# A change to a kernel

A Trainium2 kernel in Tile. Each change is traced through the code before it is run; then its result is given, and at the end why.

## The inputs

From the reference program:

~~~python
D_MODEL = 1024
BATCH = 1
SEQ = 1024
DEPTH = 1
D_MIX = D_MODEL
D_CONV = D_MIX // 2
CONV_GROUPS = 8
D_GLA = D_MIX - D_CONV
GLA_HEADS = 4
HEAD_V = D_GLA // GLA_HEADS
HEAD_K = HEAD_V // 2
D_GLA_K = GLA_HEADS * HEAD_K
GATE_RANK = 16
GATE_NORMALIZER = 16.0
CHUNK = 64
D_FF = 2816
CONV_WIDTH = 3
EPS = 1e-6
SPLIT_SIZES = (D_CONV, D_CONV, D_CONV,
               D_GLA_K, D_GLA_K, D_GLA, D_GLA,
               GATE_RANK, GATE_RANK)
D_IN = sum(SPLIT_SIZES)
kernel_name = "hybrid_shortconv_gla_convffn_encoder"
_drawn_inputs = setup_inputs
def setup_inputs(seed: int = 0) -> dict:
    key = jax.random.key(seed)
    ks = jax.random.split(key, 20)
    f32 = jnp.float32
    nrm = lambda k, shape, scale: jax.random.normal(k, shape, f32) * scale
    gain = lambda k, shape: 1.0 + 0.05 * jax.random.normal(k, shape, f32)
    return {
        "x": jax.random.normal(ks[0], (BATCH, SEQ, D_MODEL), f32),
        "norm_mix_pre": gain(ks[1], (DEPTH, D_MODEL)),
        "norm_mix_post": gain(ks[2], (DEPTH, D_MODEL)),
        "norm_ffn_pre": gain(ks[3], (DEPTH, D_MODEL)),
        "norm_ffn_post": gain(ks[4], (DEPTH, D_MODEL)),
        "w_in": nrm(ks[5], (DEPTH, D_MODEL, D_IN), D_MODEL ** -0.5),
        "conv_a": nrm(ks[6], (DEPTH, CONV_WIDTH, D_CONV), CONV_WIDTH ** -0.5),
        "gate_up_fwd": nrm(ks[7], (DEPTH, GATE_RANK, D_GLA_K), GATE_RANK ** -0.5),
        "gate_bias_fwd": nrm(ks[8], (DEPTH, D_GLA_K), 0.1),
        "gate_up_bwd": nrm(ks[9], (DEPTH, GATE_RANK, D_GLA_K), GATE_RANK ** -0.5),
        "gate_bias_bwd": nrm(ks[10], (DEPTH, D_GLA_K), 0.1),
        "gla_head_norm": gain(ks[11], (DEPTH, HEAD_V)),
        "w_out": nrm(ks[12], (DEPTH, D_MIX, D_MODEL), D_MIX ** -0.5),
        "w_up": nrm(ks[13], (DEPTH, D_MODEL, 2 * D_FF), D_MODEL ** -0.5),
        "conv_ffn": nrm(ks[14], (DEPTH, CONV_WIDTH, 2 * D_FF), CONV_WIDTH ** -0.5),
        "w_down": nrm(ks[15], (DEPTH, D_FF, D_MODEL), D_FF ** -0.5),
    }
def setup_inputs(seed=0):
    import zlib
    import numpy as np
    out = dict(_drawn_inputs(seed))
    spreads = {}
    factors = {'gate_bias_fwd': 4.621, 'gate_bias_bwd': 4.306}
    for name, (base, spread) in spreads.items():
        noise = np.random.default_rng([zlib.crc32(name.encode()), seed]).standard_normal(out[name].shape)
        drawn = base * np.exp(spread * noise) if base else spread * noise
        out[name] = jnp.asarray(drawn.astype(out[name].dtype))
    for name, factor in factors.items():
        out[name] = (out[name] * factor).astype(out[name].dtype)
    return out
~~~

## The kernel

This version passes the check below. Parts that the changes do not touch are left out, as marked.

~~~python
from contextlib import ExitStack
import concourse.bass as bass
import concourse.tile as tile
from concourse import mybir
from concourse.masks import make_identity
from concourse._compat import with_exitstack
F32 = mybir.dt.float32
F32R = mybir.dt.float32r
I32 = mybir.dt.int32
AF = mybir.ActivationFunctionType
ALU = mybir.AluOpType
PSUM = bass.MemoryType.PSUM
DRAM = bass.MemoryType.DRAM
P = 128
D = 1024
L = 1024
KT = D // P
NT = L // P
HALF = 512
HEADS = 4
DK = 64
DV = 128
CH = 64
NC = L // CH
RANK = 16
FF = 2816
NFC = FF // P
EPS = 1e-6
O_GB, O_GC, O_GV, O_Q, O_K, O_V, O_GO, O_LR = 0, 512, 1024, 1536, 1792, 2048, 2560, 3072
VR = 544
VH = VR // 2
NQ = NFC // 2
# ... lines 33 to 53 left out
):
# ... lines 55 to 59 left out
    w_up = w_up[0].rearrange("(k p) n -> p k n", p=P)
    w_down = w_down[0]
    cpool = ctx.enter_context(tc.tile_pool(name="cpool", bufs=1))
    actp = ctx.enter_context(tc.tile_pool(name="actp", bufs=4))
    ypool = ctx.enter_context(tc.tile_pool(name="ypool", bufs=8))
    wpool = ctx.enter_context(tc.tile_pool(name="wpool", bufs=6))
    rawp = ctx.enter_context(tc.tile_pool(name="rawp", bufs=3))
    psp = ctx.enter_context(tc.tile_pool(name="psp", bufs=4, space=PSUM))
    dramp = ctx.enter_context(tc.tile_pool(name="dramp", bufs=8, space=DRAM))
    def ps_tile(name):
        return psp.tile([P, 1024], F32, tag="ps", name=name)
    def act_tile(name):
        return actp.tile([P, KT, HALF], F32R, tag="act", name=name)
    ident = cpool.tile([P, P], F32, tag="ident", name="ident")
    make_identity(nc, ident)
    eps = cpool.tile([P, 1], F32, tag="eps", name="eps")
    nc.vector.memset(eps, EPS)
    small = ctx.enter_context(tc.tile_pool(name="small", bufs=4))
    pinned = [False]
    def keep(ins):
        return tc.keep_in_program_order(ins) if pinned[0] else ins
    def rstd_of(ss, width, rest=None):
        n = ss.shape[1]
        v = small.tile([P, n], F32, tag=f"rv{n}", name="rv")
        a = small.tile([P, n], F32, tag=f"rs{n}", name="rs")
        t = small.tile([P, n], F32, tag=f"rt{n}", name="rt")
# ... lines 86 to 97 left out
    def gain_tile(pool, g, name, bufs):
        t = pool.tile([P, D], F32, tag=name, name=name, bufs=bufs)
        nc.sync.dma_start(out=t, in_=g[0:1, :].broadcast_to([P, D]))
        return t
    def split_weight(raw, shape, name, pool=None, tag="w"):
        pool = pool or wpool
        hi = pool.tile(shape, F32R, tag=tag, name=name + "h")
        lo = pool.tile(shape, F32R, tag=tag, name=name + "l")
        nc.scalar.copy(hi, raw)
        nc.vector.tensor_sub(lo, raw, hi.bitcast(F32))
        return hi, lo
    def load_cols(pieces, name):
        n = sum(w for _, _, w in pieces)
        raw = rawp.tile([P, KT, n], F32, tag="raw", name=name + "r")
        o = 0
        for src, c0, w in pieces:
            nc.sync.dma_start(out=raw[:, :, o : o + w], in_=src[:, :, c0 : c0 + w])
            o += w
        return split_weight(raw, [P, KT, n], name)
    def act_table(name):
        tc.keep_in_program_order(nc.scalar.preload_act_table_set(name))
    def feature_chunk_halves(w, act, name, apart=False):
        wh, wl = w
        ps = ps_tile(name)
# ... lines 122 to 134 left out
    def feature_chunk(w, act, name):
        wh, wl = w
        ps = ps_tile(name)
        o = [ps[:, hf * HALF : (hf + 1) * HALF] for hf in range(2)]
        for k in range(KT):
            for a, wt in ((0, wh), (1, wh), (0, wl)):
                for hf in range(2):
                    nc.tensor.matmul(o[hf], wt[:, k, :], act[hf][a][:, k, :], start=(k == 0 and wt is wh and a == 0),
                                     stop=(k == KT - 1 and wt is wl))
            if between:
                between.pop(0)()
        return ps
    def transpose_steps(h, act, t, name, parts=1):
        hi, lo = act[t // 4]
        sl = slice((t % 4) * P, (t % 4 + 1) * P)
# ... lines 150 to 162 left out
    def transpose_split(h, act, t, name, parts=1):
        for _ in transpose_steps(h, act, t, name, parts):
            pass
    hT = [(act_tile(f"hTh{i}"), act_tile(f"hTl{i}")) for i in range(2)]
    mix = ExitStack()
    gp = mix.enter_context(tc.tile_pool(name="gp", bufs=1))
    V = [gp.tile([P, HEADS * DV], F32, tag=f"V{t}", name=f"V{t}") for t in range(NT)]
    lrT = gp.tile([96, L], F32R, tag="lrT", name="lrT")
    NPB = 21
    prm = cpool.tile([P, P + NPB], F32, tag="prm", name="prm")
    act_table("natural_log_exp_and_others")
    with ExitStack() as n1:
        np_ = n1.enter_context(tc.tile_pool(name="np", bufs=2))
        xts = [np_.tile([P, D], F32, tag="x", name=f"x{t}", bufs=4) for t in range(NT)]
        lr96 = np_.tile([P, NT, 96], F32R, tag="lr96", name="lr96", bufs=1)
        def load_x(t):
            nc.sync.dma_start(out=xts[t], in_=x[t * P : (t + 1) * P, :])
        def load_vr(i):
            pool = rawp if i < 3 else np_
            raw = pool.tile([P, 2, VR], F32, tag="raw", name=f"vr{i}r", bufs=3 if i < 3 else 1)
            nc.sync.dma_start(out=raw[:, :, 0:512], in_=w_in[:, 2 * i : 2 * i + 2, O_V : O_V + 512])
            nc.sync.dma_start(out=raw[:, :, 512:VR], in_=w_in[:, 2 * i : 2 * i + 2, O_LR : O_LR + 32])
            return raw
# ... lines 186 to 193 left out
        def vr_tiles(i):
            pool = wpool if i < 3 else np_
            return [pool.tile([P, 2, VR], F32R, tag="w", name=f"vr{i}{c}") for c in "hl"]
        vrw = [vr_tiles(i) for i in range(4)]
        def split_hi(i):
            keep(nc.scalar.copy(vrw[i][0], vraw[i]))
        def split_lo(i):
            keep(nc.vector.tensor_sub(vrw[i][1], vraw[i], vrw[i][0].bitcast(F32)))
        def norm_stats(t):
            hs[t] = h = np_.tile([P, D], F32, tag="h", name=f"h{t}")
            ss = small.tile([P, 1], F32, tag="ss", name=f"ss{t}")
            keep(nc.scalar.activation(h, xts[t], AF.Square, accum_out=ss))
            return rstd_of(ss, D)
        def norm_scale(t, rs, parts=1):
            for i in range(parts):
                r = slice(i * D // parts, (i + 1) * D // parts)
                keep(nc.vector.scalar_tensor_tensor(hs[t][:, r], xts[t][:, r], rs[:, 0:1], g1[:, r],
                                                    op0=ALU.mult, op1=ALU.mult))
# ... lines 212 to 230 left out
        def take(it, n):
            for _ in range(n):
                next(it, None)
# ... lines 234 to 270 left out
        stk = np_.tile([P, 2, P], F32, tag="stk", name="stk", bufs=1)
# ... lines 272 to 286 left out
    def ffn_tap(t, r):
        return prm[:, t * 44 + r : t * 44 + r + 1]
    def conv_tap(t, r):
        return prm[:, 132 + t * 4 + r : 132 + t * 4 + r + 1]
    g_head = prm[:, 144:145]
    def gate_bias(h):
        return prm[:, 145 + h : 146 + h]
    up_raw = gp.tile([32, HEADS, P], F32, tag="upraw", name="upraw")
    up96 = gp.tile([96, HEADS, P], F32R, tag="up96", name="up96")
# ... lines 296 to 301 left out
    mask = gp.tile([P, 2, CH], I32, tag="mask", name="mask")
    rst = gp.tile([P, NC, CH], F32, tag="rst", name="rst")
    rstv = rst.rearrange("p c i -> p (c i)")
    Am = gp.tile([P, 2, HALF], F32, tag="Am", name="Am")
# ... lines 306 to 318 left out
    mp = mix.enter_context(tc.tile_pool(name="mp", bufs=1))
    def unit(tag, name, dt=F32, bufs=1):
        return mp.tile([P, L], dt, tag=tag, name=name, bufs=bufs)
    yT = [None] * KT
    def gla_head(h):
# ... lines 324 to 345 left out
        cl = small.tile([P, NC], F32, tag="cl", name=f"cl{h}")
        dec = small.tile([P, NC], F32, tag="dec", name=f"dec{h}")
# ... lines 348 to 366 left out
        A = mp.tile([P, HALF], F32, tag="A", name=f"A{h}")
        S = mp.tile([P, NC, DV], F32, tag="S", name=f"S{h}")
        nc.gpsimd.memset(S[0:DK, 0, :], 0.0)
        nc.gpsimd.memset(S[DK:P, NC - 1, :], 0.0)
        tiles = {}
        def scores(i):
# ... lines 373 to 375 left out
            for c in range(4 * i, 4 * i + 4):
                r = slice((c % 2) * CH, (c % 2 + 1) * CH)
                tk = slice(c * CH, (c + 1) * CH)
                for d in range(2):
                    dr = slice(d * DK, (d + 1) * DK)
                    o0 = d * HALF + (c // 2) * CH
                    nc.tensor.matmul(sc[r, o0 : o0 + CH], kin[dr, tk], qd[dr, tk], start=True, stop=True)
            if i == 3:
                for d in range(2):
# ... lines 385 to 389 left out
        def states(i):
            b = i // 2
            if i % 2 == 0:
                tiles["kv"] = ps_tile(f"kv{h}_{b}")
            kv = tiles["kv"]
            for c8 in range(4 * (i % 2), 4 * (i % 2) + 4):
                t = b * 4 + c8 // 2
                par = c8 % 2
                r = slice(par * CH, (par + 1) * CH)
                o0 = par * HALF + (c8 // 2) * DV
                nc.tensor.matmul(kv[:, o0 : o0 + DV], koT[r, t * P : (t + 1) * P], V[t][r, h * DV : (h + 1) * DV],
                                 start=True, stop=True)
            if i % 2 == 0:
                return
            kvv = kv.rearrange("p (a i d) -> p a i d", a=2, d=DV)
            for par in range(2):
                lo_c = b * 8 + par
                n = 4 if lo_c + 6 + 1 <= NC - 1 else 3
                nc.scalar.copy(S[0:DK, lo_c + 1 : lo_c + 1 + 2 * n - 1 : 2, :], kvv[0:DK, par, 0:n, :])
                i0 = 1 if lo_c == 0 else 0
                c0 = lo_c + 2 * i0
                n = 4 - i0
                nc.scalar.copy(S[DK:P, c0 - 1 : c0 - 1 + 2 * n - 1 : 2, :], kvv[DK:P, par, i0:4, :])
            if b == 1:
                scan()
        def step_f(c):
            nc.vector.scalar_tensor_tensor(S[0:DK, c + 1, :], S[0:DK, c, :], dec[0:DK, c : c + 1], S[0:DK, c + 1, :],
                                           op0=ALU.mult, op1=ALU.add)
        def step_b(c):
            nc.vector.scalar_tensor_tensor(S[DK:P, c - 1, :], S[DK:P, c, :], dec[DK:P, c : c + 1], S[DK:P, c - 1, :],
                                           op0=ALU.mult, op1=ALU.add)
        def scan():
            for c in range(1, 8):
                step_f(c)
            for i in range(8, 15):
                step_b(NC + 6 - i)
                step_f(i)
            for c in range(7, 0, -1):
                step_b(c)
        for step, i in ((scores, 0), (states, 0), (states, 1), (states, 2), (states, 3), (scores, 1), (scores, 2), (scores, 3)):
            between.append(lambda step=step, i=i: step(i))
        yield
        po = ps_tile(f"po{h}")
        for c in range(NC):
            par = c % 2
            r = slice(par * CH, (par + 1) * CH)
            t = c // 2
            o = po[r, t * DV : (t + 1) * DV]
            nc.tensor.matmul(o, qd[:, c * CH : (c + 1) * CH], S[:, c, :], start=True, stop=False)
            nc.tensor.matmul(o, A[r, t * CH : (t + 1) * CH], V[t][r, h * DV : (h + 1) * DV], start=False, stop=True)
        on = unit("sq", f"on{h}")
        ov = on.rearrange("p (t d) -> p t d", d=DV)
        nc.scalar.activation(on, po, AF.Square)
        ss = small.tile([P, NT], F32, tag="ssh", name=f"ssh{h}")
# ... lines 444 to 446 left out
        yield
        pt = ps_tile(f"pot{h}")
        for t in range(NT):
            nc.tensor.transpose(pt[:, t * P : (t + 1) * P], on[:, t * P : (t + 1) * P], ident)
        nc.vector.scalar_tensor_tensor(yT[4 + h], pt, g_head, yT[4 + h], op0=ALU.mult, op1=ALU.mult)
    def swish_gate(h):
        w = load_cols([(w_in, O_GO + h * P, P)], f"go{h}")
        ps = feature_chunk(w, hT, f"pgo{h}")
        yT[4 + h] = ypool.tile([P, L], F32, tag="y", name=f"yT{4 + h}")
        nc.scalar.activation(yT[4 + h], ps, AF.Silu)
    def conv_tile(j, last):
        w = load_cols([(w_in, O_GC + j * P, P)], f"gc{j}")
        ps = feature_chunk(w, hT, f"pgc{j}")
        c = unit("cc", f"c{j}")
        nc.scalar.copy(c, ps)
        yield
        w = load_cols([(w_in, O_GV + j * P, P)], f"gv{j}")
# ... lines 464 to 472 left out
        yT[j] = ypool.tile([P, L], F32, tag="y", name=f"yT{j}")
        if last:
            pinned[0] = True
            for i, ps in enumerate(feature_chunk_halves(w, hT, f"pgb{j}", True)):
                if i % 2:
                    r = slice(i // 2 * HALF, (i // 2 + 1) * HALF)
                    nc.vector.tensor_mul(yT[j][:, r], u[:, r], ps[:, r])
            pinned[0] = False
        else:
            nc.vector.tensor_mul(yT[j], u, feature_chunk(w, hT, f"pgb{j}"))
    def conv_steps():
        for j in range(4):
            yield from conv_tile(j, j == 3)
            yield
# ... lines 487 to 495 left out
    for h in range(HEADS):
# ... lines 497 to 502 left out
        if h + 2 < HEADS:
            next(gla[h + 2])
        else:
            next(fill, None)
        next(gla[h], None)
    for _ in fill:
        pass
    mix.close()
    ffn = ctx.enter_context(ExitStack())
    act2 = ffn.enter_context(tc.tile_pool(name="act2", bufs=3))
    w2p = ffn.enter_context(tc.tile_pool(name="w2p", bufs=5))
    def act2_tile(name, shape=(P, KT, HALF)):
        return act2.tile(list(shape), F32R, tag="act2", name=name)
    def split(hi, lo, src):
        nc.scalar.copy(hi, src)
        nc.vector.tensor_sub(lo, src, hi.bitcast(F32))
    korder = [4, 5, 6, 7, 0, 1, 2, 3]
    wo_h = [act2_tile(f"woh{g}", (P, 4, D)) for g in range(2)]
    wo_l = act2_tile("wol0", (P, 4, D))
    wo = {}
    for i, k in enumerate(korder):
        raw = rawp.tile([P, D], F32, tag="raw", name=f"wo{k}r")
        nc.sync.dma_start(out=raw, in_=w_out[k * P : (k + 1) * P, :])
        lo = wo_l[:, i, :] if i < 4 else w2p.tile([P, D], F32R, tag="w", name=f"wol{k}")
        wo[k] = (wo_h[i // 4][:, i % 4, :], lo)
        split(*wo[k], raw)
    yS = [(act_tile(f"yh{i}"), act_tile(f"yl{i}")) for i in range(2)]
    def split_y(hf):
        for k in korder:
            split(yS[hf][0][:, k, :], yS[hf][1][:, k, :], yT[k][:, hf * HALF : (hf + 1) * HALF])
    x2d = [dramp.tile([P, D], F32, tag="x2d", name=f"x2d{t}") for t in range(NT)]
    ep = ExitStack()
    op = ep.enter_context(tc.tile_pool(name="op", bufs=2))
    gpost = gain_tile(op, norm_mix_post, "gpost", 1)
    g2 = gain_tile(op, norm_ffn_pre, "g2", 1)
    hn = [None] * NT
    def row_tile(name):
        return ypool.tile([P, D], F32, tag="y", name=name)
    def w_out_tile(t):
        xt = op.tile([P, D], F32, tag="xr", name=f"xr{t}")
        nc.sync.dma_start(out=xt, in_=x[t * P : (t + 1) * P, :])
        ps = ps_tile(f"pw{t}")
        yh, yl = yS[t // 4]
        sl = slice((t % 4) * P, (t % 4 + 1) * P)
        for i, k in enumerate(korder):
            wh, wl = wo[k]
            for q, (a, w) in enumerate(((yh, wh), (yh, wl), (yl, wh))):
                for n in range(2):
                    ins = nc.tensor.matmul(ps[:, n * HALF : (n + 1) * HALF], a[:, k, sl], w[:, n * HALF : (n + 1) * HALF],
                                           start=(i == 0 and q == 0), stop=(i == KT - 1 and q == 2))
                    if t == 0:
                        tc.keep_in_program_order(ins)
        tmp = row_tile(f"tmp{t}")
        hn[t] = tmp
        ss = small.tile([P, 1], F32, tag="ss", name=f"ssy{t}")
        nc.scalar.activation(tmp, ps, AF.Square, accum_out=ss)
        rs = rstd_of(ss, D)
        x2 = row_tile(f"x2_{t}")
        nc.vector.scalar_tensor_tensor(x2, ps, rs[:, 0:1], gpost, op0=ALU.mult, op1=ALU.mult)
        nc.vector.tensor_add(x2, x2, xt)
        nc.sync.dma_start(out=x2d[t], in_=x2)
        ss = small.tile([P, 1], F32, tag="ss", name=f"ssx{t}")
        nc.scalar.activation(tmp, x2, AF.Square, accum_out=ss)
        rs = rstd_of(ss, D)
        nc.vector.scalar_tensor_tensor(tmp, x2, rs[:, 0:1], g2, op0=ALU.mult, op1=ALU.mult)
    b1 = []
    sums = [None] * 4
    b22 = [None] * 2
    def h2_transpose(t):
        ps = ps_tile(f"tx2_{t}").rearrange("p (k t) -> p k t", t=P)
        for k in range(KT):
            nc.tensor.transpose(ps[:, k, :], hn[t][:, k * P : (k + 1) * P], ident)
        i = t % 4
        sl = slice(i * P, (i + 1) * P)
        if t == 0:
            b1.extend((act_tile("b1h"), act_tile("b1l")))
        if t < 4:
            split(b1[0][:, :, sl], b1[1][:, :, sl], ps)
            return
        if i % 2 == 0:
            b22[i // 2] = row_tile(f"b22_{i}").rearrange("p (i k t) -> p i k t", i=2, t=P)
        last = b22[i // 2][:, i % 2]
        sums[i] = row_tile(f"sums{i}").rearrange("p (k t) -> p k t", t=P)
        t3, t2 = sums[i][:, 0:4], sums[i][:, 4:8]
        nc.scalar.copy(last, ps[:, 4:8, :])
        nc.vector.tensor_sub(t3, last, ps[:, 0:4, :])
        nc.gpsimd.tensor_add(t2, t3, b1[0][:, 0:4, sl].bitcast(F32))
        nc.gpsimd.tensor_add(t2, t2, b1[1][:, 0:4, sl].bitcast(F32))
    split_y(0)
    w_out_tile(0)
    split_y(1)
    for t in range(1, 5):
        w_out_tile(t)
    h2_transpose(0)
    h2_transpose(1)
    w_out_tile(5)
    h2_transpose(2)
    h2_transpose(3)
    w_out_tile(6)
    h2_transpose(4)
    w_out_tile(7)
    h2_transpose(5)
    n_w = [0]
    def w_tile(name, shape):
        n_w[0] += 1
        pool = wpool if n_w[0] % 11 < 6 else w2p
        return pool.tile(shape, F32R, tag="w", name=name)
    def product(o, a, b, start):
        (ah, al), (bh, bl) = a, b
        for k in range(4):
            for q, (w, m) in enumerate(((ah, bh), (ah, bl), (al, bh))):
                nc.tensor.matmul(o, w[:, k, :], m[:, k, :], start=start and k == 0 and q == 0, stop=k == 3 and q == 2,
                                 skip_group_check=True)
    def load_up(c):
        raw = []
        for r in (c, NFC + c):
            raw.append(rawp.tile([P, KT, P], F32, tag="raw", name=f"u{r}r"))
            nc.sync.dma_start(out=raw[-1], in_=w_up[:, :, r * P : (r + 1) * P])
        return raw
    def split_gate(c, rg):
        h, l = (w_tile(f"ug{c}{x}", [P, KT, P]) for x in "hl")
        split(h, l, rg)
        return (h[:, 0:4], l[:, 0:4]), (h[:, 4:8], l[:, 4:8])
    def split_rest(c, rg, rv, s12, s34):
        w = w_tile(f"uv{c}", [P, 2, 4, P])
        h12, l12, h34, l34 = (w_tile(f"us{c}{x}", [P, 2, 4, P]) for x in ("12h", "12l", "34h", "34l"))
        split(h12, l12, s12)
        split(h34, l34, s34)
        split(w[:, 0], w[:, 1], rv[:, 4:8, :])
        return [(h12[:, 0], l12[:, 0]), (h12[:, 1], l12[:, 1]), (h34[:, 0], l34[:, 0]), (h34[:, 1], l34[:, 1]),
                (w[:, 0], w[:, 1])]
    def weight_sums(c, rg, rv):
        s12, s34 = (sp.tile([P, 2, 4, P], F32, tag="s", name=f"us{c}{x}") for x in ("12", "34"))
        nc.gpsimd.tensor_add(s12[:, 0], rv[:, 0:4, :], rv[:, 4:8, :])
        nc.gpsimd.tensor_sub(s12[:, 1], s12[:, 0], rg[:, 0:4, :])
        nc.gpsimd.tensor_sub(s34[:, 0], rg[:, 0:4, :], rv[:, 0:4, :])
        nc.gpsimd.tensor_sub(s34[:, 1], rg[:, 4:8, :], s12[:, 1])
        return s12, s34
    pair = {}
    def up_first(c):
        rg, rv = load_up(c)
        a11, a12 = split_gate(c, rg)
        ab = ps_tile(f"pab{c}")
        cg, cv = row_tile(f"cg{c}"), row_tile(f"cv{c}")
        product(ab[:, 0:HALF], a11, (b1[0][:, 0:4], b1[1][:, 0:4]), True)
        nc.scalar.copy(cv[:, 0:HALF], ab[:, 0:HALF])
        pair[c] = (rg, rv, a12, ab, cg, cv)
    def up_second(c):
        rg, rv, a12, ab, cg, cv = pair[c]
        product(ab[:, 0:HALF], a12, (b1[0][:, 4:8], b1[1][:, 4:8]), False)
        nc.scalar.copy(cg[:, 0:HALF], ab[:, 0:HALF])
    up_first(0)
    h2_transpose(6)
    up_first(1)
    h2_transpose(7)
    up_second(0)
    up_second(1)
    ep.close()
    sp = ffn.enter_context(tc.tile_pool(name="sp", bufs=4))
    T = {}
    def block_tile(n, name):
        T[n] = act_tile(name) if n in (1, 2) else act2_tile(name)
        v = T[n].rearrange("p (a k) t -> p a k t", a=2)
        T[n] = (v[:, 0], v[:, 1])
        return T[n]
    more = [None] * 4
    for n in (2, 1, 3, 4, 5):
        h, l = block_tile(n, f"t{n}")
        for i in range(4):
            sl = slice(i * P, (i + 1) * P)
            t3, t2, last = sums[i][:, 0:4], sums[i][:, 4:8], b22[i // 2][:, i % 2]
            if n == 1:
                more[i] = sp.tile([P, 2, 4, P], F32, tag="s", name=f"t14_{i}")
                nc.gpsimd.tensor_sub(more[i][:, 0], last, t2)
                nc.gpsimd.tensor_sub(more[i][:, 1], b1[0][:, 4:8, sl].bitcast(F32), t2)
                nc.gpsimd.tensor_add(more[i][:, 1], more[i][:, 1], b1[1][:, 4:8, sl].bitcast(F32))
            src = {1: more[i][:, 0] if more[i] is not None else None, 2: t2, 3: t3,
                   4: more[i][:, 1] if more[i] is not None else None, 5: last}[n]
            split(h[:, :, sl], l[:, :, sl], src)
    act_d = [dramp.tile([P, 7, HALF], F32, tag="actd", name=f"actd{q}", bufs=NQ) for q in range(NQ)]
    wd_d = [dramp.tile([P, 4, HALF], F32, tag="wdd", name=f"wdd{q}", bufs=NQ) for q in range(NQ)]
    odd = {}
    cpair = [None]
    def dwconv(r, src, name):
        u = row_tile(name)
        nc.scalar.activation(u, src, AF.Copy, scale=ffn_tap(1, r))
        nc.vector.scalar_tensor_tensor(u[:, 1:L], src[:, 0 : L - 1], ffn_tap(0, r), u[:, 1:L], op0=ALU.mult, op1=ALU.add)
        nc.vector.scalar_tensor_tensor(u[:, 0 : L - 1], src[:, 1:L], ffn_tap(2, r), u[:, 0 : L - 1],
                                       op0=ALU.mult, op1=ALU.add)
        return u
    def up(c):
        early = c in pair
        if early:
            rg, rv, a12, ab, cg, cv = pair[c]
        else:
            rg, rv = load_up(c)
        s12, s34 = weight_sums(c, rg, rv)
        if not early:
            a11, a12 = split_gate(c, rg)
            ab = ps_tile(f"pab{c}")
            cg, cv = row_tile(f"cg{c}"), row_tile(f"cv{c}")
        s1, s2, s3, s4, a22 = split_rest(c, rg, rv, s12, s34)
        if c % 2 == 0:
            cpair[0] = ps_tile(f"pc{c}")
        pa, pb = ab[:, 0:HALF], ab[:, HALF:L]
        pc = cpair[0][:, (c % 2) * HALF : (c % 2 + 1) * HALF]
        lo, hi = slice(0, HALF), slice(HALF, L)
        if not early:
            product(pa, a11, (b1[0][:, 0:4], b1[1][:, 0:4]), True)
            nc.scalar.copy(cv[:, lo], pa)
        product(pb, s2, T[2], True)
        nc.vector.tensor_add(cg[:, hi], cv[:, lo], pb)
        product(pc, s1, T[1], True)
        product(pb, s3, T[3], False)
        nc.vector.tensor_add(cv[:, hi], cv[:, lo], pb)
        nc.vector.tensor_add(cv[:, hi], cv[:, hi], pc)
        if not early:
            product(pa, a12, (b1[0][:, 4:8], b1[1][:, 4:8]), False)
            nc.scalar.copy(cg[:, lo], pa)
        product(pb, a22, T[4], False)
        nc.vector.tensor_add(cv[:, lo], cv[:, lo], pb)
        product(pc, s4, T[5], False)
        nc.vector.tensor_add(cg[:, hi], cg[:, hi], pc)
        uv = dwconv(NFC + c, cv, f"uv{c}")
        ug = dwconv(c, cg, f"uu{c}")
        nc.scalar.activation(ug, ug, AF.Silu)
        nc.vector.tensor_mul(ug, ug, uv)
        q = c // 2
        if c % 2 == 0:
            odd[q] = ug
            nc.sync.dma_start(out=act_d[q][:, 0, :], in_=ug[:, lo])
            return
        a1, a2 = odd[q], ug
        nc.sync.dma_start(out=act_d[q][:, 1:3, :].rearrange("p a t -> p (a t)"), in_=a2)
        z12, z34 = (sp.tile([P, 2, HALF], F32, tag="s", name=f"as{q}{x}") for x in ("12", "34"))
        nc.gpsimd.tensor_add(z12[:, 0], a1[:, hi], a2[:, hi])
        nc.gpsimd.tensor_sub(z12[:, 1], z12[:, 0], a1[:, lo])
        nc.gpsimd.tensor_sub(z34[:, 0], a1[:, lo], a1[:, hi])
        nc.gpsimd.tensor_sub(z34[:, 1], a2[:, lo], z12[:, 1])
        nc.sync.dma_start(out=act_d[q][:, 3:5, :], in_=z12)
        nc.sync.dma_start(out=act_d[q][:, 5:7, :], in_=z34)
    def down_sums(q):
        w1, w2 = (rawp.tile([P, D], F32, tag="raw", name=f"wd{2 * q + i}r") for i in range(2))
        for i, w in enumerate((w1, w2)):
            nc.sync.dma_start(out=w, in_=w_down[(2 * q + i) * P : (2 * q + i + 1) * P, :])
        lo, hi = slice(0, HALF), slice(HALF, D)
        z12, z34 = (sp.tile([P, 2, HALF], F32, tag="s", name=f"ws{q}{x}") for x in ("12", "34"))
        nc.gpsimd.tensor_sub(z12[:, 0], w1[:, hi], w1[:, lo])
        nc.gpsimd.tensor_sub(z12[:, 1], w2[:, hi], z12[:, 0])
        nc.gpsimd.tensor_sub(z34[:, 0], w2[:, hi], w1[:, hi])
        nc.gpsimd.tensor_sub(z34[:, 1], w2[:, lo], z12[:, 1])
        nc.sync.dma_start(out=wd_d[q][:, 0:2, :], in_=z12)
        nc.sync.dma_start(out=wd_d[q][:, 2:4, :], in_=z34)
    for c in range(NFC):
        up(c)
        if c % 2:
            down_sums(c // 2)
    act_table("natural_log_exp_and_others")
    gpost2 = sp.tile([P, D], F32, tag="s", name="gpost2")
    nc.sync.dma_start(out=gpost2, in_=norm_ffn_post[0:1, :].broadcast_to([P, D]))
    which = {1: (0, None, 0, 0), 2: (1, None, 1, 0), 3: (6, None, 1, HALF), 4: (2, 3), 5: (3, 0), 6: (4, 1), 7: (5, 2)}
    n_op = [0]
    def operands(m, q, tile=None):
        raw = rawp.tile([P, 2, HALF], F32, tag="raw", name=f"d{m}_{q}r")
        w = which[m]
        nc.sync.dma_start(out=raw[:, 0, :], in_=act_d[q][:, w[0], :])
        if w[1] is None:
            r = (2 * q + w[2]) * P
            nc.sync.dma_start(out=raw[:, 1, :], in_=w_down[r : r + P, w[3] : w[3] + HALF])
        else:
            nc.sync.dma_start(out=raw[:, 1, :], in_=wd_d[q][:, w[1], :])
        if m == 1 and q < 2:
            h, l = (w_tile(f"d{m}_{q}{x}", [P, 2, HALF]) for x in "hl")
        else:
            if q % 2 == 0 or (m == 1 and q == 2):
                n_op[0] += 1
                open_tile[0] = act2_tile(f"d{m}_{q}") if n_op[0] % 7 in (1, 3, 5) else act_tile(f"d{m}_{q}")
            b = open_tile[0][:, 4 * (q % 2) : 4 * (q % 2) + 4, :]
            h, l = b[:, 0:2], b[:, 2:4]
        split(h, l, raw)
        return h, l
    open_tile = [None]
    def passes(o, h, l, t, start, stop, r=slice(0, HALF)):
        sl = slice(t * P, (t + 1) * P)
        for i, (a, b) in enumerate(((h, h), (h, l), (l, h))):
            nc.tensor.matmul(o, a[:, 0, sl], b[:, 1, r], start=start and i == 0, stop=stop and i == 2,
                             skip_group_check=True)
    def big_product(m, banks, start):
        for q in range(NQ):
            h, l = operands(m, q)
            for t in range(4):
                passes(banks[t], h, l, t, start and q == 0, q == NQ - 1)
    def four_banks(name):
        tiles = [ps_tile(f"{name}{i}") for i in range(2)]
        return [tiles[t // 2][:, (t % 2) * HALF : (t % 2 + 1) * HALF] for t in range(4)]
    lo, hi = slice(0, HALF), slice(HALF, D)
    y = [row_tile(f"y{t}") for t in range(NT)]
    pa = four_banks("pda")
    big_product(1, pa, True)
    for t in range(4):
        nc.scalar.copy(y[4 + t][:, lo], pa[t])
    pb = four_banks("pdb")
    big_product(6, pb, True)
    for t in range(4):
        nc.vector.tensor_add(y[t][:, hi], y[4 + t][:, lo], pb[t])
    big_product(2, pa, False)
    for t in range(4):
        nc.scalar.copy(y[t][:, lo], pa[t])
    big_product(7, pb, False)
    for t in range(4):
        nc.vector.tensor_add(y[4 + t][:, hi], y[4 + t][:, lo], pb[t])
    pa = four_banks("pdc")
    big_product(5, pa, True)
    for t in range(4):
        nc.vector.tensor_add(y[4 + t][:, hi], y[4 + t][:, hi], pa[t])
    big_product(4, pb, False)
    for t in range(4):
        nc.vector.tensor_add(y[4 + t][:, lo], y[4 + t][:, lo], pb[t])
    ops3 = [operands(3, q) for q in range(NQ)]
    def out_tile(t):
        x2 = sp.tile([P, D], F32, tag="s", name=f"x2r{t}")
        nc.sync.dma_start(out=x2, in_=x2d[t])
        o = w_tile(f"o{t}", [P, D]).bitcast(F32)
        yg = w_tile(f"yg{t}", [P, D]).bitcast(F32)
        ss = small.tile([P, 3], F32, tag="ssf", name=f"ssf{t}")
        return x2, o, yg, ss
    def finish(t, x2, yg, o, rs):
        for r in (lo, hi) if t == 3 else (slice(0, D),):
            nc.vector.scalar_tensor_tensor(o[:, r], yg[:, r], rs[:, 0:1], x2[:, r], op0=ALU.mult, op1=ALU.add)
            nc.sync.dma_start(out=out[t * P : (t + 1) * P, r], in_=o[:, r])
    for t in range(4, NT):
        x2, o, yg, ss = out_tile(t)
        nc.scalar.activation(o, y[t], AF.Square, accum_out=ss[:, 0:1])
        nc.gpsimd.tensor_mul(yg, y[t], gpost2)
        finish(t, x2, yg, o, rstd_of(ss[:, 0:1], D))
    for t in range(4):
        x2, o, yg, ss = out_tile(t)
        nc.scalar.activation(o[:, lo], y[t][:, lo], AF.Square, accum_out=ss[:, 0:1])
        nc.gpsimd.tensor_mul(yg[:, lo], y[t][:, lo], gpost2[:, lo])
        rest = eps[:, 0:1]
        edges = (0, 256, HALF) if t == 3 else (0, HALF)
        n_p = len(edges) - 1
        for i, (e0, e1) in enumerate(zip(edges, edges[1:])):
            for q in range(NQ):
                passes(pa[t][:, e0:e1], *ops3[q], t, False, q == NQ - 1, slice(e0, e1))
            r = slice(HALF + e0, HALF + e1)
            nc.vector.tensor_add(y[t][:, r], y[t][:, r], pa[t][:, e0:e1])
            nc.scalar.activation(o[:, r], y[t][:, r], AF.Square, accum_out=ss[:, i + 1 : i + 2])
            mul = nc.vector.tensor_mul if t == 3 and i == n_p - 1 else nc.gpsimd.tensor_mul
            s1 = ss[:, i : i + 1]
            nc.vector.tensor_scalar(s1, s1, 1.0 / D, rest, op0=ALU.mult, op1=ALU.add)
            rest = s1
            mul(yg[:, r], y[t][:, r], gpost2[:, r])
        finish(t, x2, yg, o, rstd_of(ss[:, n_p : n_p + 1], D, rest))
    ffn.close()
_INS = ['x', 'norm_mix_pre', 'norm_mix_post', 'norm_ffn_pre', 'norm_ffn_post', 'w_in', 'conv_a',
        'gate_up_fwd', 'gate_bias_fwd', 'gate_up_bwd', 'gate_bias_bwd', 'gla_head_norm',
        'w_out', 'w_up', 'conv_ffn', 'w_down']
_OUTS = [((1, 1024, 1024), 'float32')]
def kernel(**inputs):
    import numpy as _np
    import concourse.bacc as _bacc
    import concourse.tile as _tile
    from concourse import mybir as _mybir
    from concourse.bass_utils import run_bass_kernel_spmd as _run
    nc = _bacc.Bacc("TRN2", target_bir_lowering=False, num_devices=1, dynamic_dma_scratch_size=1024)
    arrays, args = {}, []
    for name in _INS:
        a = _np.ascontiguousarray(inputs[name])
        arrays[f"in_{name}_dram"] = a
        args.append(nc.dram_tensor(f"in_{name}_dram", a.shape, _mybir.dt.from_np(a.dtype), kind="ExternalInput").ap())
    for i, (shape, dtype) in enumerate(_OUTS):
        dt = _mybir.dt.from_np(_np.dtype(dtype))
        args.append(nc.dram_tensor(f"out_{i}_dram", shape, dt, kind="ExternalOutput").ap())
    with _tile.TileContext(nc) as tc:
        kernel_body(tc, *args)
    r = _run(nc, [arrays], core_ids=[0])
# ... lines 880 to 882 left out
~~~

## The check

Each version is built for the chip and then run in the instruction-level simulator with its race detector on. The run must end, and the outputs must be finite and agree with the reference within bounds. A version can fail by a data race, a semaphore race, a deadlock, NaN or inf, wrong values, a read of memory that it has not written, or a refusal by the build. The simulator fills memory that was never written with NaN and refuses most reads of bytes that still belong to an earlier tile. Tile gives a tile its slot at its first write; tiles of one tag take their slots in the order in which the code first writes them, while other ready work may be reordered; a deadlock over slots is found when the kernel is built.

## Change 1, to the kernel above

~~~diff
--- before.py
+++ after.py
@@ -510,7 +510,7 @@
     mix.close()
     ffn = ctx.enter_context(ExitStack())
     act2 = ffn.enter_context(tc.tile_pool(name="act2", bufs=3))
-    w2p = ffn.enter_context(tc.tile_pool(name="w2p", bufs=5))
+    w2p = ffn.enter_context(tc.tile_pool(name="w2p", bufs=4))
     def act2_tile(name, shape=(P, KT, HALF)):
         return act2.tile(list(shape), F32R, tag="act2", name=name)
     def split(hi, lo, src):
@@ -586,8 +586,8 @@
         t3, t2 = sums[i][:, 0:4], sums[i][:, 4:8]
         nc.scalar.copy(last, ps[:, 4:8, :])
         nc.vector.tensor_sub(t3, last, ps[:, 0:4, :])
-        nc.gpsimd.tensor_add(t2, t3, b1[0][:, 0:4, sl].bitcast(F32))
-        nc.gpsimd.tensor_add(t2, t2, b1[1][:, 0:4, sl].bitcast(F32))
+        nc.vector.tensor_add(t2, t3, b1[0][:, 0:4, sl].bitcast(F32))
+        nc.vector.tensor_add(t2, t2, b1[1][:, 0:4, sl].bitcast(F32))
     split_y(0)
     w_out_tile(0)
     split_y(1)
@@ -598,14 +598,10 @@
     w_out_tile(5)
     h2_transpose(2)
     h2_transpose(3)
-    w_out_tile(6)
-    h2_transpose(4)
-    w_out_tile(7)
-    h2_transpose(5)
     n_w = [0]
     def w_tile(name, shape):
         n_w[0] += 1
-        pool = wpool if n_w[0] % 11 < 6 else w2p
+        pool = wpool if n_w[0] % 10 < 6 else w2p
         return pool.tile(shape, F32R, tag="w", name=name)
     def product(o, a, b, start):
         (ah, al), (bh, bl) = a, b
@@ -613,72 +609,102 @@
             for q, (w, m) in enumerate(((ah, bh), (ah, bl), (al, bh))):
                 nc.tensor.matmul(o, w[:, k, :], m[:, k, :], start=start and k == 0 and q == 0, stop=k == 3 and q == 2,
                                  skip_group_check=True)
-    def load_up(c):
-        raw = []
-        for r in (c, NFC + c):
-            raw.append(rawp.tile([P, KT, P], F32, tag="raw", name=f"u{r}r"))
-            nc.sync.dma_start(out=raw[-1], in_=w_up[:, :, r * P : (r + 1) * P])
+    def load_chunk(r):
+        raw = rawp.tile([P, KT, P], F32, tag="raw", name=f"u{r}r")
+        nc.sync.dma_start(out=raw, in_=w_up[:, :, r * P : (r + 1) * P])
         return raw
     def split_gate(c, rg):
         h, l = (w_tile(f"ug{c}{x}", [P, KT, P]) for x in "hl")
         split(h, l, rg)
         return (h[:, 0:4], l[:, 0:4]), (h[:, 4:8], l[:, 4:8])
-    def split_rest(c, rg, rv, s12, s34):
+    def split_sums(c, z, name):
+        h, l = (w_tile(f"us{c}{name}{x}", [P, 2, 4, P]) for x in "hl")
+        split(h, l, z)
+        return (h[:, 0], l[:, 0]), (h[:, 1], l[:, 1])
+    def split_last(c, rv):
         w = w_tile(f"uv{c}", [P, 2, 4, P])
-        h12, l12, h34, l34 = (w_tile(f"us{c}{x}", [P, 2, 4, P]) for x in ("12h", "12l", "34h", "34l"))
-        split(h12, l12, s12)
-        split(h34, l34, s34)
         split(w[:, 0], w[:, 1], rv[:, 4:8, :])
-        return [(h12[:, 0], l12[:, 0]), (h12[:, 1], l12[:, 1]), (h34[:, 0], l34[:, 0]), (h34[:, 1], l34[:, 1]),
-                (w[:, 0], w[:, 1])]
+        return w[:, 0], w[:, 1]
     def weight_sums(c, rg, rv):
         s12, s34 = (sp.tile([P, 2, 4, P], F32, tag="s", name=f"us{c}{x}") for x in ("12", "34"))
         nc.gpsimd.tensor_add(s12[:, 0], rv[:, 0:4, :], rv[:, 4:8, :])
+        nc.gpsimd.tensor_sub(s34[:, 0], rg[:, 0:4, :], rv[:, 0:4, :])
         nc.gpsimd.tensor_sub(s12[:, 1], s12[:, 0], rg[:, 0:4, :])
-        nc.gpsimd.tensor_sub(s34[:, 0], rg[:, 0:4, :], rv[:, 0:4, :])
         nc.gpsimd.tensor_sub(s34[:, 1], rg[:, 4:8, :], s12[:, 1])
         return s12, s34
     pair = {}
-    def up_first(c):
-        rg, rv = load_up(c)
-        a11, a12 = split_gate(c, rg)
-        ab = ps_tile(f"pab{c}")
-        cg, cv = row_tile(f"cg{c}"), row_tile(f"cv{c}")
-        product(ab[:, 0:HALF], a11, (b1[0][:, 0:4], b1[1][:, 0:4]), True)
-        nc.scalar.copy(cv[:, 0:HALF], ab[:, 0:HALF])
-        pair[c] = (rg, rv, a12, ab, cg, cv)
-    def up_second(c):
-        rg, rv, a12, ab, cg, cv = pair[c]
-        product(ab[:, 0:HALF], a12, (b1[0][:, 4:8], b1[1][:, 4:8]), False)
-        nc.scalar.copy(cg[:, 0:HALF], ab[:, 0:HALF])
-    up_first(0)
+    N_EARLY = 3
+    def begin_loads(c):
+        pair.setdefault(c, {}).update(rg=load_chunk(c), rv=load_chunk(NFC + c))
+    def begin(c, gate_alone=False):
+        if gate_alone:
+            pair[c] = dict(rg=load_chunk(c))
+        else:
+            begin_loads(c)
+        pair[c]["a11"], pair[c]["a12"] = split_gate(c, pair[c]["rg"])
+    def first(c, cv=None):
+        s = pair[c]
+        s["ab"] = ab = ps_tile(f"pab{c}")
+        s["cv"] = row_tile(f"cv{c}") if cv is None else cv
+        product(ab[:, 0:HALF], s["a11"], (b1[0][:, 0:4], b1[1][:, 0:4]), True)
+        nc.scalar.copy(s["cv"][:, 0:HALF], ab[:, 0:HALF])
+    def second(c):
+        s = pair[c]
+        product(s["ab"][:, 0:HALF], s["a12"], (b1[0][:, 4:8], b1[1][:, 4:8]), False)
+    begin(0)
+    w_out_tile(6)
+    h2_transpose(4)
+    begin(1, True)
+    begin(2, True)
+    w_out_tile(7)
+    ep.close()
+    sp = ffn.enter_context(tc.tile_pool(name="sp", bufs=3))
+    def early_cv(c):
+        return sp.tile([P, D], F32, tag="z", bufs=2, name=f"cv{c}")
+    h2_transpose(5)
+    first(0)
     h2_transpose(6)
-    up_first(1)
+    first(1, early_cv(1))
     h2_transpose(7)
-    up_second(0)
-    up_second(1)
-    ep.close()
-    sp = ffn.enter_context(tc.tile_pool(name="sp", bufs=4))
+    second(0)
+    first(2, early_cv(2))
+    second(1)
+    second(2)
     T = {}
     def block_tile(n, name):
         T[n] = act_tile(name) if n in (1, 2) else act2_tile(name)
         v = T[n].rearrange("p (a k) t -> p a k t", a=2)
         T[n] = (v[:, 0], v[:, 1])
         return T[n]
-    more = [None] * 4
-    for n in (2, 1, 3, 4, 5):
+    def split_block(n, src):
         h, l = block_tile(n, f"t{n}")
         for i in range(4):
             sl = slice(i * P, (i + 1) * P)
-            t3, t2, last = sums[i][:, 0:4], sums[i][:, 4:8], b22[i // 2][:, i % 2]
-            if n == 1:
-                more[i] = sp.tile([P, 2, 4, P], F32, tag="s", name=f"t14_{i}")
-                nc.gpsimd.tensor_sub(more[i][:, 0], last, t2)
-                nc.gpsimd.tensor_sub(more[i][:, 1], b1[0][:, 4:8, sl].bitcast(F32), t2)
-                nc.gpsimd.tensor_add(more[i][:, 1], more[i][:, 1], b1[1][:, 4:8, sl].bitcast(F32))
-            src = {1: more[i][:, 0] if more[i] is not None else None, 2: t2, 3: t3,
-                   4: more[i][:, 1] if more[i] is not None else None, 5: last}[n]
-            split(h[:, :, sl], l[:, :, sl], src)
+            split(h[:, :, sl], l[:, :, sl], src(i))
+    def last_block(i):
+        return b22[i // 2][:, i % 2]
+    def sum_1(i):
+        t1, t2 = sums[i][:, 0:4], sums[i][:, 4:8]
+        nc.vector.tensor_sub(t1, last_block(i), t2)
+        return t1
+    def sum_4(i):
+        sl = slice(i * P, (i + 1) * P)
+        t4 = sums[i][:, 4:8]
+        nc.gpsimd.tensor_sub(t4, b1[0][:, 4:8, sl].bitcast(F32), t4)
+        nc.gpsimd.tensor_add(t4, t4, b1[1][:, 4:8, sl].bitcast(F32))
+        return t4
+    def sum_weights(c):
+        s = pair[c]
+        s["s12"], s["s34"] = weight_sums(c, s["rg"], s["rv"])
+    sum_weights(0)
+    split_block(2, lambda i: sums[i][:, 4:8])
+    pair[0]["s1"], pair[0]["s2"] = split_sums(0, pair[0]["s12"], "a")
+    split_block(3, lambda i: sums[i][:, 0:4])
+    pair[0]["s3"], pair[0]["s4"] = split_sums(0, pair[0]["s34"], "b")
+    split_block(1, sum_1)
+    split_block(4, sum_4)
+    pair[0]["a22"] = split_last(0, pair[0]["rv"])
+    split_block(5, last_block)
     act_d = [dramp.tile([P, 7, HALF], F32, tag="actd", name=f"actd{q}", bufs=NQ) for q in range(NQ)]
     wd_d = [dramp.tile([P, 4, HALF], F32, tag="wdd", name=f"wdd{q}", bufs=NQ) for q in range(NQ)]
     odd = {}
@@ -690,39 +716,53 @@
         nc.vector.scalar_tensor_tensor(u[:, 0 : L - 1], src[:, 1:L], ffn_tap(2, r), u[:, 0 : L - 1],
                                        op0=ALU.mult, op1=ALU.add)
         return u
+    def sixth(c):
+        s = pair[c]
+        product(s["ab"][:, HALF:L], s["s2"], T[2], True)
+        s["cg"] = row_tile(f"cg{c}")
+        nc.vector.tensor_add(s["cg"][:, HALF:L], s["cv"][:, 0:HALF], s["ab"][:, HALF:L])
     def up(c):
-        early = c in pair
-        if early:
-            rg, rv, a12, ab, cg, cv = pair[c]
-        else:
-            rg, rv = load_up(c)
-        s12, s34 = weight_sums(c, rg, rv)
-        if not early:
-            a11, a12 = split_gate(c, rg)
-            ab = ps_tile(f"pab{c}")
-            cg, cv = row_tile(f"cg{c}"), row_tile(f"cv{c}")
-        s1, s2, s3, s4, a22 = split_rest(c, rg, rv, s12, s34)
+        s = pair[c]
+        n = c + 1
+        t = pair.setdefault(n, {}) if n < NFC else None
+        if t is not None:
+            begin_loads(n)
+            sum_weights(n)
         if c % 2 == 0:
             cpair[0] = ps_tile(f"pc{c}")
-        pa, pb = ab[:, 0:HALF], ab[:, HALF:L]
         pc = cpair[0][:, (c % 2) * HALF : (c % 2 + 1) * HALF]
         lo, hi = slice(0, HALF), slice(HALF, L)
+        early = c < N_EARLY
         if not early:
-            product(pa, a11, (b1[0][:, 0:4], b1[1][:, 0:4]), True)
-            nc.scalar.copy(cv[:, lo], pa)
-        product(pb, s2, T[2], True)
-        nc.vector.tensor_add(cg[:, hi], cv[:, lo], pb)
-        product(pc, s1, T[1], True)
-        product(pb, s3, T[3], False)
+            first(c)
+        ab, cv = s["ab"], s["cv"]
+        pa, pb = ab[:, 0:HALF], ab[:, HALF:L]
+        if not early or c == 0:
+            sixth(c)
+        cg = s["cg"]
+        if t is not None and "a11" not in t:
+            t["a11"], t["a12"] = split_gate(n, t["rg"])
+        if not early:
+            second(c)
+        if n < N_EARLY:
+            t["s1"], t["s2"] = split_sums(n, t["s12"], "a")
+            sixth(n)
+        nc.scalar.copy(cg[:, lo], pa)
+        product(pb, s["s3"], T[3], False)
         nc.vector.tensor_add(cv[:, hi], cv[:, lo], pb)
+        if t is not None and n >= N_EARLY:
+            t["s1"], t["s2"] = split_sums(n, t["s12"], "a")
+        product(pc, s["s1"], T[1], True)
         nc.vector.tensor_add(cv[:, hi], cv[:, hi], pc)
-        if not early:
-            product(pa, a12, (b1[0][:, 4:8], b1[1][:, 4:8]), False)
-            nc.scalar.copy(cg[:, lo], pa)
-        product(pb, a22, T[4], False)
+        product(pb, s["a22"], T[4], False)
         nc.vector.tensor_add(cv[:, lo], cv[:, lo], pb)
-        product(pc, s4, T[5], False)
+        if t is not None:
+            t["s3"], t["s4"] = split_sums(n, t["s34"], "b")
+        product(pc, s["s4"], T[5], False)
         nc.vector.tensor_add(cg[:, hi], cg[:, hi], pc)
+        if t is not None:
+            t["a22"] = split_last(n, t["rv"])
+        del pair[c]
         uv = dwconv(NFC + c, cv, f"uv{c}")
         ug = dwconv(c, cg, f"uu{c}")
         nc.scalar.activation(ug, ug, AF.Silu)
@@ -734,11 +774,11 @@
             return
         a1, a2 = odd[q], ug
         nc.sync.dma_start(out=act_d[q][:, 1:3, :].rearrange("p a t -> p (a t)"), in_=a2)
-        z12, z34 = (sp.tile([P, 2, HALF], F32, tag="s", name=f"as{q}{x}") for x in ("12", "34"))
-        nc.gpsimd.tensor_add(z12[:, 0], a1[:, hi], a2[:, hi])
-        nc.gpsimd.tensor_sub(z12[:, 1], z12[:, 0], a1[:, lo])
-        nc.gpsimd.tensor_sub(z34[:, 0], a1[:, lo], a1[:, hi])
-        nc.gpsimd.tensor_sub(z34[:, 1], a2[:, lo], z12[:, 1])
+        z12, z34 = (sp.tile([P, 2, HALF], F32, tag="z", bufs=2, name=f"as{q}{x}") for x in ("12", "34"))
+        nc.vector.tensor_add(z12[:, 0], a1[:, hi], a2[:, hi])
+        nc.vector.tensor_sub(z12[:, 1], z12[:, 0], a1[:, lo])
+        nc.vector.tensor_sub(z34[:, 0], a1[:, lo], a1[:, hi])
+        nc.vector.tensor_sub(z34[:, 1], a2[:, lo], z12[:, 1])
         nc.sync.dma_start(out=act_d[q][:, 3:5, :], in_=z12)
         nc.sync.dma_start(out=act_d[q][:, 5:7, :], in_=z34)
     def down_sums(q):
@@ -746,10 +786,10 @@
         for i, w in enumerate((w1, w2)):
             nc.sync.dma_start(out=w, in_=w_down[(2 * q + i) * P : (2 * q + i + 1) * P, :])
         lo, hi = slice(0, HALF), slice(HALF, D)
-        z12, z34 = (sp.tile([P, 2, HALF], F32, tag="s", name=f"ws{q}{x}") for x in ("12", "34"))
+        z12, z34 = (sp.tile([P, 2, HALF], F32, tag="z", bufs=2, name=f"ws{q}{x}") for x in ("12", "34"))
         nc.gpsimd.tensor_sub(z12[:, 0], w1[:, hi], w1[:, lo])
+        nc.gpsimd.tensor_sub(z34[:, 0], w2[:, hi], w1[:, hi])
         nc.gpsimd.tensor_sub(z12[:, 1], w2[:, hi], z12[:, 0])
-        nc.gpsimd.tensor_sub(z34[:, 0], w2[:, hi], w1[:, hi])
         nc.gpsimd.tensor_sub(z34[:, 1], w2[:, lo], z12[:, 1])
         nc.sync.dma_start(out=wd_d[q][:, 0:2, :], in_=z12)
         nc.sync.dma_start(out=wd_d[q][:, 2:4, :], in_=z34)
@@ -761,9 +801,13 @@
     gpost2 = sp.tile([P, D], F32, tag="s", name="gpost2")
     nc.sync.dma_start(out=gpost2, in_=norm_ffn_post[0:1, :].broadcast_to([P, D]))
     which = {1: (0, None, 0, 0), 2: (1, None, 1, 0), 3: (6, None, 1, HALF), 4: (2, 3), 5: (3, 0), 6: (4, 1), 7: (5, 2)}
-    n_op = [0]
+    n_op, n_raw = [0], [0]
     def operands(m, q, tile=None):
-        raw = rawp.tile([P, 2, HALF], F32, tag="raw", name=f"d{m}_{q}r")
+        n_raw[0] += 1
+        if n_raw[0] % 5 < 3:
+            raw = rawp.tile([P, 2, HALF], F32, tag="raw", name=f"d{m}_{q}r")
+        else:
+            raw = sp.tile([P, 2, HALF], F32, tag="z", bufs=2, name=f"d{m}_{q}r")
         w = which[m]
         nc.sync.dma_start(out=raw[:, 0, :], in_=act_d[q][:, w[0], :])
         if w[1] is None:
@@ -771,10 +815,10 @@
             nc.sync.dma_start(out=raw[:, 1, :], in_=w_down[r : r + P, w[3] : w[3] + HALF])
         else:
             nc.sync.dma_start(out=raw[:, 1, :], in_=wd_d[q][:, w[1], :])
-        if m == 1 and q < 2:
+        if m == 1 and q < 4:
             h, l = (w_tile(f"d{m}_{q}{x}", [P, 2, HALF]) for x in "hl")
         else:
-            if q % 2 == 0 or (m == 1 and q == 2):
+            if q % 2 == 0:
                 n_op[0] += 1
                 open_tile[0] = act2_tile(f"d{m}_{q}") if n_op[0] % 7 in (1, 3, 5) else act_tile(f"d{m}_{q}")
             b = open_tile[0][:, 4 * (q % 2) : 4 * (q % 2) + 4, :]
@@ -843,10 +887,14 @@
         edges = (0, 256, HALF) if t == 3 else (0, HALF)
         n_p = len(edges) - 1
         for i, (e0, e1) in enumerate(zip(edges, edges[1:])):
+            r = slice(HALF + e0, HALF + e1)
+            bank, fresh = pa[t], t == 3 and i == 1
+            if fresh:
+                nc.vector.tensor_add(y[t][:, r], y[t][:, r], bank[:, e0:e1])
+                bank = ps_tile("pdl")
             for q in range(NQ):
-                passes(pa[t][:, e0:e1], *ops3[q], t, False, q == NQ - 1, slice(e0, e1))
-            r = slice(HALF + e0, HALF + e1)
-            nc.vector.tensor_add(y[t][:, r], y[t][:, r], pa[t][:, e0:e1])
+                passes(bank[:, e0:e1], *ops3[q], t, fresh and q == 0, q == NQ - 1, slice(e0, e1))
+            nc.vector.tensor_add(y[t][:, r], y[t][:, r], bank[:, e0:e1])
             nc.scalar.activation(o[:, r], y[t][:, r], AF.Square, accum_out=ss[:, i + 1 : i + 2])
             mul = nc.vector.tensor_mul if t == 3 and i == n_p - 1 else nc.gpsimd.tensor_mul
             s1 = ss[:, i : i + 1]
~~~

### Trace

1. Hunks in order.
 - `w2p` goes from `bufs=5` to 4.
 - The `t2` sums in `h2_transpose` move from gpsimd to vector.
 - `w_out_tile(6)`, `w_out_tile(7)` and transposes 4 and 5 move later, and `w_tile` uses modulus 10.
 - `load_up`/`split_rest`/`up_first`/`up_second` become `begin`, `first`, `second`, `split_sums`, `split_last`; `sp` becomes tag "s" with 3 slots plus tag "z" with 2.
 - `more` is replaced by in-place `sum_1`/`sum_4`, with block order 2, 3, 1, 4, 5.
 - `up(c)` prepares chunk c+1; `sixth` is split off.
 - `as`/`ws` tiles use tag "z", and some of their operations change engine or order.
 - `operands` alternates raw slots between `rawp` and "z"; `m == 1` uses `w_tile` for `q < 4`.
 - The last quarter of t=3 uses a new PSUM tile `pdl`.

2. Space. `w2p` loses one 4 KiB slot. `sp` grows from 4 x 4 KiB to 5 x 4 KiB. `op` held xr 2 + gpost + g2 = 16 KiB and is closed by `ep.close()` before `sp` opens, after the last traced use in `w_out_tile(7)`. With `sp` open the total is unchanged: -4096 + 4096 bytes. With `op` open it is 4 KiB lower.

3. w slots. `n % 10 < 6` sends n=1..5 and 10 to `wpool` (6 slots) and 6..9 to `w2p` (4). Tile n therefore needs no more than tile n-10 and those before it released. Chunk 0 to 2 gates are n=1..6, us0 7..10, uv0 11. The 11th needs ug0h, last read by `second(0)`, which is earlier in the code. In up(0), 12..16 need ug0l, ug1 and ug2, all finished by `second(2)`. In up(1), 17..21 need us0 and uv0, finished in up(0). In up(2), ug3 is 22, 23 (us1a); us3a is 24, 25 (us1b); us3b is 26, 27, where 27 needs 17 = us2a h, last read by `product(pc, s["s1"], ...)` above it; uv3 is 28. In steady state, seven tiles per chunk, ug(n) needs usb(c), while usa(n) needs uv(c) and ug(c)h; each use must be checked against code position.

4. Correction to the last mapping: the chunk of ug(n) starts at i, and chunk c starts at i-7, chunk c-1 at i-14. So i-10 is position 4 of chunk c-1, its usb h, finished in up(c-1). usa(n) needs i-8 = uv(c-1) and i-7 = ug(c)h, and `second(c)` precedes that split. usb(n) needs ug(c)l and usa(c)h, read by `s1` above. uv(n) needs usa(c)l. All are earlier in the code.

5. One exception: ug2l is n=6, the first `w_tile` in `w2p`, and its four slots hold wol for the last four of `korder`, read until `w_out_tile(7)`, which is later than `begin(2, True)`. Does that lock? The blocked instruction is the `tensor_sub` into ug2l. `w_out_tile(7)` reads `wo`, `yS`, an xr tile, rows and a PSUM tile; none depends on ug2l or on a tile queued behind it. Other ready work may be placed first, so the slot comes free. The base kernel had the same shape: cg0 was first written in `up_second(0)` while b22 x2, sums x4, cv0 and cv1 filled all 8 rows, which only the later block splits released.

6. Raw slots, 3. rg0 and rv0 stay until `sum_weights(0)` and `split_last(0)`. rg1 takes the third and ends with `split_gate(1)`, so rg2 reuses it. In up(0), `begin_loads(1)` loads rg again and rv1, so `weight_sums(1)` does not read a stale rg: `update(rg=load_chunk(c), ...)` replaces it. For n=3, `setdefault(n, {})` yields the same dict that `begin_loads` updates, and "a11" is then absent, so `split_gate` runs.

7. Tag "z", 2 slots. cv1 and cv2 are written by `first(1)` and `first(2)`. cv1 is last read by `dwconv(NFC + 1, ...)`. as0 12 then takes its slot. as0 34 needs another, but z12 cannot leave, because `tensor_sub(z34[:, 1], a2[:, lo], z12[:, 1])` reads it. So as0 34 needs cv2 gone, and cv2 goes only with uv2 in up(2), after `down_sums(0)` in the code.

8. Is there a cycle through up(2)? uv2 needs cv2, made from ab2, pc2, s1, s3 and a22 of chunk 2. Those weights were split in up(1), before as0. pc2 takes the PSUM slot of ab0, finished in up(0). uv2's row follows uu1 in tag order; live rows are ug0, ug1, cg2 and at most a few more, under 8. The blocked `down_sums(0)` holds two raw slots, rg3 takes the third and rv3 queues behind; those feed chunk 3 only, and no operation leading to uv2 waits for them. ug3 is also not needed. So uv2 can be placed past the blocked vector subtraction, cv2 is freed, and as0 34, ws0 and rv3 follow. No cycle.

9. PSUM slots, 4: ab0, ab1, ab2, pc0 are exactly four, and tx7 precedes ab2 with only ab0 and ab1 held. pc2 follows ab0; ab3 follows ab1, read last in up(1).

10. Values in `up`. Order on pb: s2 with start True, read into cg hi; s3 added, read into cv hi with cv lo; a22 added, read into cv lo. On pc: s1, added to cv hi; s4, added to cg hi. That is the former sequence. On pa: a11, copied to cv lo, then a12, copied to cg lo; for c<3 these are issued by `first`/`second`, and cg lo is copied in up. The skill's PSUM page says `first_mm` clears the whole 2 KiB bank on the written quadrants: pa and pb are separate 2 KiB halves of a tile, and the pc halves likewise, so no clear reaches another group.

11. Blocks. t3 is split in block 3 before `sum_1` overwrites it. `sum_1` gives last - t2, and `sum_4` gives b1h - t2 + b1l in place after blocks 2 and 1 read t2. Both equal the old `more`. Act slots: b1h, b1l, t2, t1; act2: t3, t4, t5.

12. Rows before up: b22 x2, sums x4, cv0 and the last hn make 8; cg0 follows hn7. Each first write can find a slot.

13. `operands`. For m=1, q=0..3 uses eight w tiles and q=4 opens a tile, so `open_tile[0]` is never None. m=1 opens 4, five products open 6 each = 34, and m=3 opens 35..40: residues 0,1,2,3,4,5 give 3 act2 and 3 act, all held at once, within 3 and 4. Raw n%5 gives 3 of `rawp` and 2 of "z" per period, matching slots. "s" with 3 holds gpost2 and two x2r tiles.

14. `pdl`. y first takes pa[3][:, 256:512], which holds the earlier m=5 product. Then the m=3 part starts fresh in columns 256:512 of a new tile, inside one bank, and is added. The sum matches. pda and pdb are finished, so slots are free. The vector read of pa[3] beside PE writes to 0:256 is same-bank, and Tile orders such pairs.

15. Engine legality. New vector operations read SBUF or at most one PSUM operand; gpsimd touches only SBUF. The skill's PSUM rule on GpSimd is respected.

16. Weighing. No value, range or space fault is found. The riskiest new accesses are as0 34 waiting for cv2 and ug2l waiting for `w_out_tile(7)`; each is closed by the absence of any path from the releasing work (`uv = dwconv(NFC + c, cv, ...)` and the matmuls of `w_out_tile(7)`) back to the blocked write. A deadlock at the build is the remaining risk. The forecast is a pass.

Verdict before the run: it passes the check (chance of passing: 80 in 100).

### Result

The version passed the check.

## Why change 1 passed

A near version deadlocked:

~~~text
DeadlockException: Deadlock detected!
Tile cg0_3584 (needed by I-3656, InstTensorCopy from kernel.py::654) is waiting for a slot of tag 'y' of pool 'ypool' (bufs=8); all of that tag's slots are held by b22_0_3484, b22_2_3608, cv0_3585, cv1_3616, sums0_3485, sums1_3578, sums2_3609, sums3_3639.
Tile u2r_3388 (needed by I-3389, InstDMACopy from kernel.py::616) is waiting for a slot of tag 'raw' of pool 'rawp' (bufs=3); all of that tag's slots are held by u1r_3380, u22r_3374, u23r_3382.
Tile us134_3804 (needed by I-3806, InstTensorTensor from kernel.py::633) is waiting for a slot of tag 's' of pool 'sp' (bufs=3); all of that tag's slots are held by us012_3703, us034_3704, us112_3803.
[cut]
~~~

From that version to this one (the hunks that bear on the fault; 4 others are left out):

~~~diff
--- before.py
+++ after.py
@@ -638,13 +636,15 @@
     N_EARLY = 3
     def begin_loads(c):
-        rg, rv = load_up(c)
-        pair[c] = dict(rg=rg, rv=rv)
-    def begin(c):
-        begin_loads(c)
+        pair.setdefault(c, {}).update(rg=load_chunk(c), rv=load_chunk(NFC + c))
+    def begin(c, gate_alone=False):
+        if gate_alone:
+            pair[c] = dict(rg=load_chunk(c))
+        else:
+            begin_loads(c)
         pair[c]["a11"], pair[c]["a12"] = split_gate(c, pair[c]["rg"])
-    def first(c):
+    def first(c, cv=None):
         s = pair[c]
         s["ab"] = ab = ps_tile(f"pab{c}")
-        s["cg"], s["cv"] = row_tile(f"cg{c}"), row_tile(f"cv{c}")
+        s["cv"] = row_tile(f"cv{c}") if cv is None else cv
         product(ab[:, 0:HALF], s["a11"], (b1[0][:, 0:4], b1[1][:, 0:4]), True)
         nc.scalar.copy(s["cv"][:, 0:HALF], ab[:, 0:HALF])
@@ -652,21 +652,23 @@
         s = pair[c]
         product(s["ab"][:, 0:HALF], s["a12"], (b1[0][:, 4:8], b1[1][:, 4:8]), False)
-        nc.scalar.copy(s["cg"][:, 0:HALF], s["ab"][:, 0:HALF])
-    for c in range(N_EARLY):
-        begin(c)
+    begin(0)
     w_out_tile(6)
     h2_transpose(4)
+    begin(1, True)
+    begin(2, True)
     w_out_tile(7)
+    ep.close()
+    sp = ffn.enter_context(tc.tile_pool(name="sp", bufs=3))
+    def early_cv(c):
+        return sp.tile([P, D], F32, tag="z", bufs=2, name=f"cv{c}")
     h2_transpose(5)
     first(0)
     h2_transpose(6)
-    first(1)
+    first(1, early_cv(1))
     h2_transpose(7)
     second(0)
-    first(2)
+    first(2, early_cv(2))
     second(1)
     second(2)
-    ep.close()
-    sp = ffn.enter_context(tc.tile_pool(name="sp", bufs=3))
     T = {}
     def block_tile(n, name):
@@ -683,12 +684,14 @@
     def last_block(i):
         return b22[i // 2][:, i % 2]
-    def sums_14(i):
+    def sum_1(i):
+        t1, t2 = sums[i][:, 0:4], sums[i][:, 4:8]
+        nc.vector.tensor_sub(t1, last_block(i), t2)
+        return t1
+    def sum_4(i):
         sl = slice(i * P, (i + 1) * P)
-        z14[i] = z = row_tile(f"t14_{i}").rearrange("p (k t) -> p k t", t=P)
-        t2 = sums[i][:, 4:8]
-        nc.vector.tensor_sub(z[:, 0:4], last_block(i), t2)
-        nc.gpsimd.tensor_sub(z[:, 4:8], b1[0][:, 4:8, sl].bitcast(F32), t2)
-        nc.gpsimd.tensor_add(z[:, 4:8], z[:, 4:8], b1[1][:, 4:8, sl].bitcast(F32))
-        return z[:, 0:4]
+        t4 = sums[i][:, 4:8]
+        nc.gpsimd.tensor_sub(t4, b1[0][:, 4:8, sl].bitcast(F32), t4)
+        nc.gpsimd.tensor_add(t4, t4, b1[1][:, 4:8, sl].bitcast(F32))
+        return t4
     def sum_weights(c):
         s = pair[c]
@@ -714,10 +717,15 @@
                                        op0=ALU.mult, op1=ALU.add)
         return u
+    def sixth(c):
+        s = pair[c]
+        product(s["ab"][:, HALF:L], s["s2"], T[2], True)
+        s["cg"] = row_tile(f"cg{c}")
+        nc.vector.tensor_add(s["cg"][:, HALF:L], s["cv"][:, 0:HALF], s["ab"][:, HALF:L])
     def up(c):
-        s = pair.pop(c)
+        s = pair[c]
         n = c + 1
-        if n < NFC:
-            if n not in pair:
-                begin_loads(n)
+        t = pair.setdefault(n, {}) if n < NFC else None
+        if t is not None:
+            begin_loads(n)
             sum_weights(n)
         if c % 2 == 0:
~~~

The pass rests on tiles that must be written before rows or raw buffers can leave.

Rule: a slot returns only after its tile's last access, and (the check) tiles of one tag are first written in code order.

Near version: `second` copied into `cg0`, and the message lists all eight "y" slots as held by two b22, four sums, cv0 and cv1. The sums and b22 rows leave only after `sums_14` reads them, yet it wrote `row_tile(f"t14_{i}")`, the same tag, behind cg0: a cycle. Here `sum_1` and `sum_4` write inside `sums[i]`, cv1 and cv2 use tag "z", and cg0 is first written in `sixth(0)`, after every block split. The kernel before the change also delayed cg0, but its `more` tiles came from `sp`, so the sums could leave.

The other two lines give a second cycle. u2r waited for u1r, u22r and u23r. Releasing u1r and u23r needs `sum_weights(1)`, whose us134 waits for us012 or us034. Their splits, and `split_last(0)`, which must run before u22r can leave, take w tiles behind ug2, which needs u2r. The w link is likely; that part of the message is cut. `begin(1, True)` loads only the gate, and `begin_loads(1)` in up(0) loads it again for `sum_weights(1)`, so u1r leaves after `split_gate(1)` and u2r can follow. Each fix tried alone: not run.

On a chip. No chip run of this version is shown, and a pass in the simulator leaves that open.

The trace in hindsight. The forecast was right. Steps 6, 11 and 12 decided it: raw reuse after `split_gate(1)`, sums in place, and seven lasting rows plus the last hn before cg0. Step 3 placed the us0 tiles behind ug2, the link in the second cycle, without naming that risk. Step 3's steady-state mapping is false, and step 4 corrects it: ug(n) needs usb(c-1), and usa(n) needs uv(c-1) and ug(c)h. The recount agrees: w tiles 22 to 28 in up(2), 34 openings before m=3, residues 0 to 5. Step 16 ranked as0 34 and ug2l above the row and raw cycles that the near version shows. The pass settles the doubts over both of those waits for the build. No step rested on left-out lines.

To carry over. When work on several chunks is moved ahead of the code that frees their buffers, follow each full tag to its releasing reader and check that this reader's own output needs no later slot of the same tag, nor of a tag that waits on it.
